# A change to a kernel

A Trainium2 kernel in raw Bass. Each change is traced through the code before it is run; then its result is given, and at the end why.

## The inputs

From the reference program:

~~~python
D_MODEL = 1024
BATCH = 1
SEQ = 512
DEPTH = 2
HEAD_DIM = 64
A_Q_HEADS = 8
A_KV_HEADS = 2
WINDOW = 128
ROPE_DIM = HEAD_DIM // 4
ROPE_THETA = 500000.0
B_HEADS = 4
B_DK = 64
B_DV = 64
C_HEADS = 4
C_DK = 64
C_DV = 64
CONV_WIDTH = 4
CHUNK = 64
D_FF = -(-8 * D_MODEL // (3 * 256)) * 256
D_MIX = A_Q_HEADS * HEAD_DIM + B_HEADS * B_DV + C_HEADS * C_DV
C_CONV_CH = C_HEADS * (2 * C_DK + C_DV)
IN_SIZES = (A_Q_HEADS * HEAD_DIM, A_KV_HEADS * HEAD_DIM, A_KV_HEADS * HEAD_DIM,
            B_HEADS * B_DK, B_HEADS * B_DK, B_HEADS * B_DV, B_HEADS * B_DV,
            C_CONV_CH, C_HEADS * C_DV, C_HEADS, C_HEADS)
D_IN = sum(IN_SIZES)
NORM_EPS = 1e-6
SSD_EXPAND = 2
SSD_INNER = SSD_EXPAND * D_MODEL
SSD_HEAD_DIM = 64
SSD_HEADS = SSD_INNER // SSD_HEAD_DIM
SSD_GROUPS = 4
SSD_STATE = 128
SSD_CONV = 5
SSD_CHUNK = 128
SSD_CONV_CH = SSD_INNER + 2 * SSD_GROUPS * SSD_STATE
DIFF_HEAD_DIM = 64
DIFF_HEADS = D_MODEL // (2 * DIFF_HEAD_DIM)
Q_BLOCK = 128
def setup_inputs(seed=0):
    out = dict(first_inputs(seed))
    for name, value in second_inputs(seed + 1).items():
        if name != "x":
            out[name + "_2"] = value
    return out
def setup_inputs(seed=0):
    import zlib
    import numpy as np
    out = dict(_drawn_inputs(seed))
    spreads = {}
    factors = {'attn_q_norm': 8.0,
     'attn_k_norm': 8.0,
     'attn_sinks': 8.0,
     'hgrn_out_norm': 6.538,
     'gdn_out_norm': 8.0,
     'norm_ffn': 2.742,
     'mem_2': 6.445,
     'conv_b_2': 64.0,
     'd_skip_2': 200.0,
     'ssd_norm_w_2': 200.0,
     'diff_lam_2': 8.0,
     'diff_norm_w_2': 64.0,
     'w_mem_kv_2': 6.172,
     'w_br_cross_2': 6.148,
     'gate_b_2': 8.0,
     'ln_g_2': 3.986,
     'ln_b_2': 3.894}
    for name, (base, spread) in spreads.items():
        noise = np.random.default_rng([zlib.crc32(name.encode()), seed]).standard_normal(out[name].shape)
        drawn = base * np.exp(spread * noise) if base else spread * noise
        out[name] = __import__('jax').numpy.asarray(drawn.astype(out[name].dtype))
    for name, factor in factors.items():
        out[name] = (out[name] * factor).astype(out[name].dtype)
    return out
~~~

## The kernel

This version passes the check below. Parts that the changes do not touch are left out, as marked.

~~~python
import math
from contextlib import ExitStack
import concourse.bass as bass
from concourse import mybir
F32 = mybir.dt.float32
F32R = mybir.dt.float32r
I32 = mybir.dt.int32
ALU = mybir.AluOpType
ACT = mybir.ActivationFunctionType
AX = mybir.AxisListType.X
D = 1024
S = 512
# ... lines 13 to 18 left out
ARENA = 25732
SLACK = 1.5
STEPS = 3
C1 = dict(nmix=0, nffn=8, adab=16, lb0=64, lb1=66, conv=68, gain=92)
# ... lines 23 to 34 left out
class Sem:
    def __init__(self, handle):
        self.handle, self.n = handle, 0
    def up(self, by=1):
        self.n += by
        return self.handle, by
# ... lines 41 to 46 left out
    def then_inc(self, sem, by):
        return self
# ... lines 49 to 55 left out
class Engine:
    def __init__(self, name, e, done):
        self.name, self.e, self.done, self.known = name, e, done, {}
        self.t = 0.0
    def wait_ge(self, *marks):
        for mark in marks:
            if mark is not None and self.known.get(mark[0], 0) < mark[1]:
                self.e.wait_ge(mark[0].handle, mark[1])
                self.known[mark[0]] = mark[1]
    def now(self):
        return (self.done, self.done.n) if self.done.n else None
    def own(self):
        if self.done.n:
            self.wait_ge((self.done, self.done.n))
class Tensor(Engine):
    def mm(self, o, pairs):
        for i, (l, r) in enumerate(pairs):
# ... lines 73 to 75 left out
        ins.then_inc(*self.done.up())
        return self.now()
    def tr(self, o, i, ident):
        self.e.transpose(o, i, ident).then_inc(*self.done.up())
        self.t += 0.11
        return self.now()
class Vector(Engine):
    def tt(self, o, a, b, op, par=False):
        if not par:
            self.own()
        self.e.tensor_tensor(o, a, b, op).then_inc(*self.done.up())
        return self.now()
    def ts(self, o, a, s1, s2, op0, op1=None, par=False):
        if not par:
            self.own()
        if op1 is None:
            self.e.tensor_scalar(o, a, s1, None, op0).then_inc(*self.done.up())
        else:
            self.e.tensor_scalar(o, a, s1, s2, op0, op1).then_inc(*self.done.up())
        return self.now()
    def stt(self, o, a, s1, b, op0, op1, par=False):
        if not par:
            self.own()
        self.e.scalar_tensor_tensor(out=o, in0=a, scalar=s1, in1=b, op0=op0, op1=op1).then_inc(*self.done.up())
        return self.now()
    def red(self, o, a, op, par=False):
        if not par:
            self.own()
        self.e.tensor_reduce(o, a, AX, op).then_inc(*self.done.up())
        return self.now()
    def rec(self, o, a, par=False):
        if not par:
            self.own()
        self.e.reciprocal(o, a).then_inc(*self.done.up())
        return self.now()
    def cp(self, o, a, par=False):
        if not par:
            self.own()
        self.e.tensor_copy(o, a).then_inc(*self.done.up())
        return self.now()
    def zero(self, o):
# ... lines 117 to 122 stand in the diff
        self.e.tensor_tensor_scan(o, a, b, 0.0, ALU.mult, ALU.add).then_inc(*self.done.up())
        return self.now()
    def pred(self, o, mask, a):
        self.e.copy_predicated(o, mask, a).then_inc(*self.done.up())
        return self.now()
    def bn_stats(self, o, a):
        self.own()
        self.e.bn_stats(o, a).then_inc(*self.done.up())
        return self.now()
    def bn_aggr(self, o, a):
        self.own()
        self.e.bn_aggr(o, a).then_inc(*self.done.up())
        return self.now()
class Scalar(Engine):
    def act(self, o, a, f, scale=1.0, bias=None, acc=None, par=False):
        if not par:
            self.own()
        kw = dict(scale=scale)
        if bias is not None:
            kw["bias"] = bias
        if acc is not None:
            kw["accum_out"] = acc
        self.e.activation(o, a, f, **kw).then_inc(*self.done.up())
        return self.now()
    def cp(self, o, a, par=False):
        return self.act(o, a, ACT.Copy, par=par)
class Dma(Engine):
    def move(self, sem, out, in_):
        if sem.n:
            self.wait_ge((sem, sem.n))
        self.e.dma_start(out, in_).then_inc(*sem.up(16))
# ... lines 154 to 165 left out
    def __init__(self, key, w, n0, nw, kt, x, ev, nt=4, by_token=True, ns=512, ready=(), before=None, after=None,
                 fence=False, ks=KS, m0=0, pool="gemm", cost_ev=(0.7, 0)):
        self.key, self.w, self.n0, self.nw, self.kt, self.x, self.ev = key, w, n0, nw, kt, x, ev
        self.nt, self.by_token, self.ns, self.ready = nt, by_token, ns, ready
        self.before, self.after, self.fence = before or {}, after or {}, fence
# ... lines 171 to 176 left out
class Ada:
    def __init__(self, l, nb, scr, last=None):
        self.key, self.l, self.nb, self.scr, self.fence, self.cost = ("ada", l, nb), l, nb, scr, False, 0
# ... lines 180 to 192 left out
def lookahead(group, warm):
    held = {n: group[n][1].cost for n in range(warm)}
    nxt, out = warm, []
    for n in range(len(group)):
        now, used = [], sum(held.values())
        while nxt < len(group):
# ... lines 199 to 205 left out
            now.append(nxt)
            nxt += 1
        held.pop(n)
        out.append(now)
    return out
def program(nc, T, out):
    ctx = ExitStack()
    with ctx:
        def sb(name, shape, dt=F32):
            return ctx.enter_context(nc.sbuf_tensor(name, shape, dt))
# ... lines 216 to 220 left out
        cst = sb("cst", [128, K_NF])
        X = sb("X", [128, 4, D])
        with nc.sbuf_tensor("HTh", [128, 8, S], F32R) as hh, nc.sbuf_tensor("HTl", [128, 8, S], F32R) as hl:
            HT = (hh, hl)
        HF = sb("HF", [128, 2, 4096])
        SPL = [(sb(f"sph{i}", [128, KS, 512], F32R), sb(f"spl{i}", [128, KS, 512], F32R)) for i in range(NSP)]
        RG = [sb(f"ring{i}", [128, KS, 512]) for i in range(RING)]
        with nc.sbuf_tensor("arena_r", [128, ARENA], F32R) as ARr:
            pass
        AR = sb("arena", [128, ARENA])
        c2 = sb("c2", [128, NC2])
        r2 = sb("r2", [128, NR2])
        c1s = sb("c1", [128, 2, NC1])
        modt = sb("modt", [128, 2, 48])
        r1 = r2[:, 0:NR1]
# ... lines 236 to 241 stand in the diff
        Gd = nc.dram_tensor("gd", (4, 128, 3072), F32, kind="Internal").ap()
        Dg = nc.dram_tensor("dgd", (4, 128, 1024), F32, kind="Internal").ap()
        Cg = nc.dram_tensor("cgd", (4, 128, 1024), F32, kind="Internal").ap()
        GTd = nc.dram_tensor("gtd", (2, 2048), F32, kind="Internal").ap()
        KVd = nc.dram_tensor("kvd", (2, 128, 4096), F32, kind="Internal").ap()
        Xd = nc.dram_tensor("xd", (128, 4, 1024), F32, kind="Internal").ap()
        banks = [ctx.enter_context(nc.psum_tensor(f"ps{i}", [128, 512], F32)) for i in range(8)]
        pe_done, dve_done, act_done, pool_done, sp_done = [sem(n) for n in (
            "pe_done", "dve_done", "act_done", "pool_done", "sp_done")]
# ... lines 251 to 257 left out
        at = Marks()
        bank_of, plans = {}, {}
# ... lines 260 to 272 left out
        def ar(off, *shape, of=None):
            n = 1
            for s in shape:
                n *= s
            assert off + n <= ARENA, (off, n)
            v = (AR if of is None else of)[:, off:off + n]
            if len(shape) == 2:
                v = v.rearrange("p (a b) -> p a b", a=shape[0])
            elif len(shape) == 3:
                v = v.rearrange("p (a b c) -> p a b c", a=shape[0], b=shape[1])
            return v
        def take(pe, key, pool="side"):
# ... lines 285 to 290 left out
        def weave(q, phase, main, sides, gates=()):
# ... lines 292 to 331 left out
            while "main" not in over:
# ... lines 333 to 337 left out
                for _ in range(STEPS):
                    who = pick([(d, n) for d, n in can() if d <= q.t + SLACK])
                    if who is None:
# ... lines 341 to 347 left out
        def group(name, items, warm=0):
            g = dict(items=items, warm=warm, ahead=lookahead(items, warm), base=len(order))
            for n, (kind, b, k0) in enumerate(items):
# ... lines 351 to 376 left out
        def act_ready(a, c):
# ... lines 378 to 381 left out
            hi, _ = halves_of(c["ws"], b.ks, b.nw)
            at["hi", c["id"]] = a.cp(hi, ring(c), par=True)
            if b.cost == 2:
                a.wait_ge(*[at[k] for k in (b.ready(c["k0"]) if callable(b.ready) else b.ready)], spare(c["xs"]))
                hi, _ = halves_of(c["xs"], b.ks, b.ns)
                at["xhi", c["id"]] = a.cp(hi, x_of(c), par=True)
        def dve_ready(v, c):
            b = c["b"]
            if c["kind"] == "ada":
                acc = b.scr[0]
# ... lines 392 to 404 left out
            hi, lo = halves_of(c["ws"], b.ks, b.nw)
            v.wait_ge(at["hi", c["id"]])
            at["lo", c["id"]] = at["ring_read", c["id"]] = v.tt(lo, ring(c), hi.bitcast(F32), ALU.subtract, par=True)
            if b.cost == 2:
                hi, lo = halves_of(c["xs"], b.ks, b.ns)
# ... lines 410 to 416 left out
        def main_pe(pe, name):
            g = groups[name]
            for n in range(len(g["items"])):
# ... lines 420 to 422 left out
                if c["kind"] == "ada":
                    if k0 + KS == 8:
                        bank = take(pe, b.key)
                        pe.wait_ge(at["adasum", b.l, b.nb])
                        acc = b.scr[0]
                        if b.nb // 2 in (2, 5):
                            pe.mm(bank[:, :], [(ones, acc)])
                        else:
                            for j in range(4):
                                pe.mm(bank[:, j:j + 1], [(acc[:, j * 128:(j + 1) * 128], ones[:, 0:1])])
                        at["ada", b.l, b.nb] = pe.now()
                    at["run", c["id"]] = pe.now()
# ... lines 435 to 444 left out
                elif callable(b.ready):
                    pe.wait_ge(*[at[k] for k in b.ready(k0)])
                elif k0 == 0:
                    pe.wait_ge(*[at[k] for k in b.ready])
                for m in range(b.nt):
# ... lines 450 to 464 left out
                    ins.then_inc(*pe.done.up())
                    if k0 + b.ks == b.kt:
                        at[b.key, m] = pe.now()
                    if m == b.nt - 1:
                        at["run", c["id"]] = pe.now()
                    d, a = b.cost_ev if k0 + b.ks == b.kt else (0, 0)
                    yield (load_d * (m == 0) + d, load_d * (m == 0) + a)
        def main_of(q, name):
            g = groups[name]
            for n in range(len(g["items"])):
# ... lines 475 to 488 left out
                for m in range(b.nt):
                    if k0 + b.ks == b.kt and q.name in b.ev:
# ... lines 491 to 496 left out
                        if (c0 or not b.pairs) and freed is not None:
# ... lines 498 to 503 left out
        def ada_dve(v, b):
            c1 = c1s[:, b.l, :]
            row, part = b.scr[1], b.nb // 2
# ... lines 507 to 517 left out
            at["mod", b.l, b.nb] = v.now()
        def ada_pool(p, b):
            row, part = b.scr[1], b.nb // 2
# ... lines 521 to 529 left out
        def rstd_dve(v, key, buf, scale, eps):
            at[key, "ms"] = v.ts(buf, buf, scale, eps, ALU.mult, ALU.add)
            v.wait_ge(at[key, "root"])
            at[key, "rstd"] = v.rec(buf, buf)
        def rstd_act(a, key, buf):
            a.wait_ge(at[key, "ms"])
            at[key, "root"] = a.act(buf, buf, ACT.Sqrt)
# ... lines 537 to 539 left out
        def start_sp(s):
# ... lines 541 to 543 left out
            at["in", "x"] = s.move(ld["x"], X[:, :, :], T["x"].rearrange("o (m p) d -> p (o m) d", p=128))
            at["in", "pos"] = s.move(ld["pos"], pos[:, :], T["pos"])
        def start_pool(p):
            at["in", "nf"] = p.move(ld["nf"], NF, T["cst"][:, K_NF:NK])
        def start_act(a):
            a.wait_ge(at["in", "c"])
            at["cond"] = a.act(cond, cc, ACT.Tanh, scale=0.5)
            a.wait_ge(at["in", "cst"], at["in", "nf"])
            for i, src in enumerate((ident, NF, NB)):
# ... lines 553 to 558 stand in the diff
            v.wait_ge(at["in", "c1"])
        def start_pe(pe):
            pe.wait_ge(at["in", "cst"])
        def angles_pe(pe, l):
            for _ in range(4):
                yield (2, 0)
            yield (0, 2)
        def angles_dve(v, l):
# ... lines 567 to 569 left out
            for which, (n, o, kf) in enumerate(((8, 0, K_F8), (32, 16, K_F32))):
                ang, rn = [sm[:, 120 + 128 * i:120 + 128 * i + 4 * n].rearrange("p (m n) -> p m n", m=4) for i in range(2)]
                v.tt(ang, bc(cst[:, kf:kf + n], 1, 4), bc(pf[:, 4 * which:4 * which + 4], 2, n), ALU.mult)
                for cos in (1, 0):
                    dst = tabs[:, :, o + (0 if cos else n):o + (0 if cos else n) + n]
                    v.ts(rn, ang, 1.0 / TWO_PI, 0.25 * cos, ALU.mult, ALU.add)
                    v.ts(rn, rn, MAGIC, None, ALU.add)
                    v.ts(rn, rn, -MAGIC, None, ALU.add)
# ... lines 578 to 580 left out
                    v.ts(dst, dst, math.pi / 2 * cos, None, ALU.add)
                    at["angles"] = v.ts(dst, dst, 3.1415925, -3.1415925, ALU.min, ALU.max)
# ... lines 583 to 590 left out
        xn = ar(0, 4, 1024)
        def norm0(q):
# ... lines 593 to 597 left out
            elif q.name == "act":
                norm_squares(q, key, [("in", "x")] * 4)
                yield
                rstd_act(q, key, sm[:, 600:604])
                yield
                norm_scale(q, key)
                yield
            elif q.name == "dve":
                yield
                q.wait_ge(at[key, "square", 3])
                rstd_dve(q, key, sm[:, 600:604], 1.0 / D, 1e-6)
# ... lines 609 to 619 stand in the diff
                a.wait_ge(at[marks[m]])
                at[key, "square", m] = a.act(j, X[:, m, :], ACT.Square, acc=sm[:, 600 + m:601 + m])
        def norm_scale(a, key):
            a.wait_ge(at[key, "rstd"])
# ... lines 624 to 633 stand in the diff
                pe.wait_ge(*[at[x] for x in marks])
# ... lines 635 to 673 stand in the diff
        HFf = HF.rearrange("p a b -> p (a b)")
        def hf(off, a, b):
            return HFf[:, off:off + a * b].rearrange("p (a b) -> p a b", a=a)
        QK, QKT, AV, PT = ar(0, 4, 640), ar(2560, 5, 512), ar(5120, 4, 128), ar(5632, 4, 512)
        BQ, Zb, BV, BG, KT, E_, XL = [ar(O_HG + 1024 * i, 1024) for i in range(7)]
# ... lines 679 to 682 left out
        CIN = [X.rearrange("p m a -> p (m a)")[:, 516 * i:516 * i + 516] for i in range(6)]
# ... lines 684 to 689 left out
        def ht_ready(key, ks):
            return lambda k0: [(key, "hth", k0 + ks - 1), (key, "htl", k0 + ks - 1)]
        def mix_blocks(l):
# ... lines 693 to 745 left out
            w_in = [Block(("q", l, j), W, 256 * j, 256, 8, HT, dict(dve=q_dve(j)), ready=HTR, **by4) for j in range(2)]
            w_in.append(Block(("kvb", l), W, 512, 256, 8, HT, dict(act=kv_act), ready=HTR, **by4))
            w_in += [Block(("hzb", l, i), W, 768 + 256 * i, 256, 8, HT, dict(act=hz_act((BQ3, Z3)[i])), nt=2, by_token=False,
                           ready=HTR, **by4) for i in range(2)]
            w_in += [Block(("c", l, 2 * nb), W, 1792 + 256 * nb, 256, 8, HT, dict(act=conv_act(2 * nb)), nt=2, by_token=False,
                           ready=HTR, **by4) for nb in range(3)]
            w_in += [Block(("cgb", l, m0), W, 2560, 264, 8, HT, dict(act=cg_act), nt=2, m0=m0, ready=HT2, pool="main")
                     for m0 in (0, 2)]
            w_in += [Block(("hvb", l, i), W, 1280 + 256 * i, 256, 8, HT, dict(act=hv_act((BV3, BG3)[i])), ready=HTR, **by4)
# ... lines 755 to 782 left out
        def mem_dve(v, l):
            yield
            v.wait_ge(at["memhi", l])
            at["memlo", l] = v.tt(MTS[1], MT_, MTS[0].bitcast(F32), ALU.subtract)
# ... lines 787 to 850 left out
        def att_act(a, l):
# ... lines 852 to 864 left out
            for n in range(10):
# ... lines 866 to 872 left out
                if n < 8:
# ... lines 874 to 878 left out
                    for h in range(4):
                        at["exps", l, n] = a.act(SC[:, h, 0:kw], SC[:, h, 0:kw], ACT.Exp, bias=mx[:, h:h + 1],
                                                 acc=su[:, h:h + 1], par=True)
# ... lines 882 to 1158 left out
        def finish_dve(v, l, which, m, o, ss, gate):
            v.wait_ge(at[(which, l, m), "root"])
# ... lines 1161 to 1206 left out
        def gdn_pe(pe, l):
# ... lines 1208 to 1220 left out
            for m in range(4):
# ... lines 1222 to 1227 left out
                ins.then_inc(*pe.done.up())
# ... lines 1229 to 1333 left out
        def gdn_act(a, l):
# ... lines 1335 to 1354 left out
            for m in range(4):
                at["csq", l, m] = a.act(SQC[:, m, :], TOK[:, m, 0:512], ACT.Square, par=True)
                a.wait_ge(at["g5", l, m])
                for h in range(4):
                    t = a.act(G5[:, m, h * 128:(h + 1) * 128], bank_of["g5", l, m][:, h * 128:(h + 1) * 128], ACT.Exp,
                              bias=Gn[:, 4 * m + h:4 * m + h + 1], par=True)
# ... lines 1361 to 1365 left out
            for m in range(4):
                yield
                for half in range(2):
                    k = 4 - 2 * half
                    a.wait_ge(at["tr_t", l, m, half])
# ... lines 1371 to 1381 left out
        def inv_act(a, l):
# ... lines 1383 to 1390 left out
            for half in range(2):
                a.wait_ge(at["qt_t", l, half])
# ... lines 1393 to 1560 left out
        def back_pool(p, l):
            p.wait_ge(at["vn_t", l, 3], at["mv_stored", l])
            at["xback", l] = p.move(ld["xback"], X[:, :, :], Xd)
# ... lines 1564 to 1570 left out
        def residual(l, g, scr, gt):
            key = ("res", l, g)
            def ev(nb):
                def dve(v, m, p):
                    tmp = scr[:, (m % 2), :]
                    v.wait_ge(at[key, "gate"])
                    t = v.tt(tmp, p, gt[:, nb * 512:(nb + 1) * 512], ALU.mult)
                    xx = X[:, m, nb * 512:(nb + 1) * 512]
# ... lines 1579 to 1583 left out
        def residual_pool(p, l, g, gt, marks):
            p.wait_ge(*[at[x] for x in marks], at["gt", l, g])
            at[("res", l, g), "gate"] = p.move(ld["gtrow" if g == 0 else "gtrow2"], gt,
                                               GTd[l, g * 1024:g * 1024 + 1024].partition_broadcast(128))
        def ffn_blocks(l):
# ... lines 1589 to 1602 left out
            for nb in range(6):
                nw = min(512, FF - nb * 512)
                out.append(Block(("gate", l, nb), T["w_gate"][l], nb * 512, nw, 8, HT, dict(act=gate_act(4 * nb)), nt=nw // 128,
                                 by_token=False, ready=HTR))
                out.append(Block(("up", l, nb), T["w_up"][l], nb * 512, nw, 8, HT, dict(dve=up_dve(4 * nb)), nt=nw // 128,
                                 by_token=False, ready=HTR))
            rs = residual(l, 1, ar(11264, 2, 512), ar(12288, 1024))
            def gate_row(p):
                residual_pool(p, l, 1, ar(12288, 1024), [(("up", l, 5), 1)])
# ... lines 1612 to 1615 left out
        def ada_chunks(which, off):
            scr = [ar(off + 512 * i, 512) for i in range(4)]
            out = []
            for n, (l, nb) in enumerate(which):
                out.append(Ada(l, nb, scr[n % 3:n % 3 + 1] + scr[3:], ("ada",) + which[n - 3] if n > 2 else None))
            return chunks(out)
        def plan_first(l):
# ... lines 1623 to 1633 left out
            up, down = ffn_blocks(l)
            up, down = chunks(up), chunks(down)
            if l == 0:
                up = braid(up, ada_chunks([(0, 10), (0, 11)] + [(1, nb) for nb in range(12)], 14336))
            group(("ffn", l), up + down, 3)
            then["mix", l] = ("ffn", l)
            then["ffn", l] = ("proj", 0) if l else ("mix", 1)
        def first(q, l):
            k = ("mix", l)
            old = [("in", "x")] * 4 if l == 0 else [(("res", 0, 1), "x", m) for m in range(4)]
            if q.name == "pool":
                q.wait_ge(at[("down", 0, 1), 3] if l else None)
                at["r1", l] = q.move(ld["r1"], r1, T["r1"][l].partition_broadcast(128))
                q.wait_ge(*[at[x] for x in old])
                at["xsave", l] = q.move(ld["xsave"], Xd, X[:, :, :])
# ... lines 1649 to 1651 left out
            mods = modt[:, l, :]
            scr = ar(4096, 2, 512)
            def mod_marks(nb):
                return lambda k: [("mod", l, nb + k // 4), ("mod", l, nb + 2 + k // 4)]
            if q.name == "dve":
                q.wait_ge(at["r1", l])
                q.ts(hw1, c1s[:, l, C1["conv"]:C1["conv"] + 24], 0.5, None, ALU.mult)
# ... lines 1659 to 1661 left out
                    norm_dve(q, k)
                ht_dve(q, k, mods[:, 8:16], mods[:, 0:8], scr)
            elif q.name == "act":
                q.wait_ge(at["r1", l])
                if l == 0:
# ... lines 1667 to 1675 stand in the diff
                norm_dve(q, k)
# ... lines 1677 to 1685 stand in the diff
        BT = X[:, 0:2, :].rearrange("p a (b c) -> p (a b) c", c=512)
        CTt = X[:, 2:4, :].rearrange("p a (b c) -> p (a b) c", c=512)
        BTK = ar(16384, 4, 512)
        STt = ar(18432, 4, 512)
        R4 = 20480
        NCV = 7
# ... lines 1692 to 1704 left out
        BL = ar(R4 + 2176, 4, 64)
# ... lines 1706 to 1711 left out
        def proj_blocks(l):
# ... lines 1713 to 1724 left out
            def stores(dst, n0, kind, n):
                def act(a, m, p):
                    i = (n + m) % 3
                    g = STG[:, i, :]
                    if kind == "silu":
                        a.wait_ge(at["stg", l, n + m - 3] if n + m > 2 else None)
                        at["stg_a", l, n + m] = a.act(g, p, ACT.Tanh, scale=0.5)
                    else:
                        a.wait_ge(at["stg_v", l, n + m])
                        at["stg_a", l, n + m] = a.act(g, g, ACT.Tanh, scale=0.5)
                def dve(v, m, p):
                    i = (n + m) % 3
                    g = STG[:, i, :]
                    if kind == "silu":
                        v.wait_ge(at["stg_a", l, n + m])
                        t = v.stt(g, g, 1.0, p, ALU.add, ALU.mult)
                        at["stg_d", l, n + m] = v.ts(g, g, 0.5, None, ALU.mult)
                    else:
# ... lines 1743 to 1745 left out
                        at["stg_d", l, n + m] = v.ts(g, g, 1.0, 0.5, ALU.mult, ALU.add) if False else v.ts(
# ... lines 1747 to 1759 left out
            def gate_free(nb):
                def before(v):
                    at["gateb_free", l, nb] = v.now()
                return before
            def z_ev(g):
                def act(a, m, p):
                    n = 4 * g + m
                    a.wait_ge(at["yz", l, n - 3] if n > 2 else at["stg", l, (39, 37, 38)[n]])
                    t = at["zs", l, n] = a.act(STG[:, n % 3, :], p, ACT.Silu, par=True)
                    return t
# ... lines 1770 to 1793 left out
            out = [Block(("dtb", l), W, 5120, 64, 8, HT, dict(dve=dt_dve), ready=HTR)]
            n = 0
            for i, nb in enumerate((4, 5, 0, 1, 2, 3)):
                out.append(Block(("x", l, nb), W, 2048 + nb * 512, 512, 8, HT, dict(act=x_act(4 * i)), by_token=False, ready=HTR,
                                 cost_ev=(0, 0.6)))
                out.append(Block(("gl", l, i), W, 11328 + i * 512, 512, 8, HT, stores(Gd, i * 512, "sig", n), ready=HTR,
                                 before=dict(pool=gate_in_pool(i), dve=gate_free(i)), cost_ev=(1.3, 0.7)))
                n += 4
            for nb in range(2):
                out.append(Block(("dg", l, nb), W, 8256 + nb * 512, 512, 8, HT, stores(Dg, nb * 512, "silu", n), ready=HTR, cost_ev=(1.3, 0.7)))
                n += 4
            for nb in range(2):
                out.append(Block(("cg", l, nb), W, 10304 + nb * 512, 512, 8, HT, stores(Cg, nb * 512, "silu", n), ready=HTR, cost_ev=(1.3, 0.7)))
                n += 4
            for nb in range(4):
                out.append(Block(("z", l, nb), W, nb * 512, 512, 8, HT, z_ev(nb), ready=HTR, cost_ev=(0.7, 0.7)))
            for nb in range(2):
                out.append(Block(("dq", l, nb), W, 5184 + nb * 512, 512, 8, HT, dict(act=raw_act(8 * nb)), ready=HTR, cost_ev=(0, 0.6)))
                out.append(Block(("dk", l, nb), W, 6208 + nb * 512, 512, 8, HT, dict(act=raw_act(8 * nb + 4)), ready=HTR, cost_ev=(0, 0.6)))
# ... lines 1813 to 1866 left out
        def ssd_pe(pe, l):
# ... lines 1868 to 1878 left out
            for n in range(34):
                for d, tri in enumerate((U, Lr)):
# ... lines 1881 to 1888 left out
                    if n < 32:
# ... lines 1890 to 1900 left out
                        ins.then_inc(*pe.done.up())
# ... lines 1902 to 1915 left out
        def ssd_act(a, l):
# ... lines 1917 to 1934 left out
            for n in range(34):
                for d in range(2):
                    if n < 32:
# ... lines 1938 to 1941 left out
                        for h in range(4):
                            t = a.act(ES[n % 2][:, d, h, :], bank[:, h * 128:(h + 1) * 128], ACT.Exp,
                                      bias=BL[:, m, h0 + h:h0 + h + 1], par=True)
# ... lines 1945 to 2101 left out
        def branch(l, which, w, kt, x, bufs, marks, scaled):
# ... lines 2103 to 2108 left out
            def pool_before(p):
# ... lines 2110 to 2120 left out
                p.wait_ge(*[at["stg", l, 8 * which + j] for j in range(8)], *[at[x] for x in marks])
# ... lines 2122 to 2241 left out
        def diff_act(a, l):
# ... lines 2243 to 2245 left out
            for n in range(36):
# ... lines 2247 to 2250 left out
                if n < 32:
                    i = n % 3
                    mn = mx_d[:, n % 4, :]
                    for c in range(2):
                        a.wait_ge(at["dmax", l, n], at["wt_t", l, n - 3] if n >= 3 else at["turned", l, 1])
                        at["dexp", l, n] = at["free", ("ds", l, n, c)] = a.act(
                            PB[:, i, c * 512:c * 512 + 512], bank_of["ds", l, n, c][:, :], ACT.Exp, scale=0.125,
                            bias=mn[:, c:c + 1], acc=su_d[:, n % 4, c:c + 1], par=True)
# ... lines 2259 to 2280 left out
        def dnorm_act(a, l):
            gain = c2[:, C2["diff"]:C2["diff"] + 1]
            for nb in range(2):
# ... lines 2284 to 2290 left out
                for k in (4 * nb, 4 * nb + 2):
                    for kk in (k, k + 1):
                        a.wait_ge(at["yd_t", l, kk], at["so", l, nb])
                        at["ydn", l, kk] = at["free", ("ydt", l, kk)] = a.act(YD[:, kk, :], bank_of["ydt", l, kk][:, :], ACT.Copy,
                                                                             scale=gain, par=True)
                    yield
        def dnorm_dve(v, l):
            li = 0.8 - 0.6 * math.exp(-0.3 * l)
            o3 = OD.rearrange("p m (h d) -> p m h d", h=8)
            for nb in range(2):
# ... lines 2301 to 2304 left out
                rstd_dve(v, ("so", l, nb), so[:, nb, :], 1.0 / 128, 1e-5)
                at["so", l, nb] = v.ts(so[:, nb, :], so[:, nb, :], 1.0 - li, None, ALU.mult)
# ... lines 2307 to 2325 left out
        def cross_pe(pe, l, i):
            PX, PXT, _, _ = cross_bufs(i)
# ... lines 2328 to 2350 left out
        def cross_dve(v, l, i):
            PX, PXT, mx, su = cross_bufs(i)
            for m in (i, i + 2):
                for g in range(2):
# ... lines 2355 to 2358 left out
                    at["csub", l, m] = at["free", ("cs", l, m, g)] = v.tt(PX[:, 2 * g:2 * g + 2, :], w, bc(mx[:, 2 * g:2 * g + 2], 2, 256),
                                                                         ALU.subtract)
# ... lines 2361 to 2363 left out
                v.rec(su, su)
# ... lines 2365 to 2376 left out
        def cross_act(a, l, i):
            PX, PXT, _, _ = cross_bufs(i)
            for m in (i, i + 2):
                a.wait_ge(at["csub", l, m])
                at["cexp", l, m] = a.act(PX, PX, ACT.Exp, scale=1.0 / 16, par=True)
# ... lines 2382 to 2405 left out
        MVr = sm[:, 544:552].rearrange("p (m s) -> p m s", m=4)
        NMR = sm[:, 552:556]
# ... lines 2408 to 2421 left out
        def mgt_dve(v, l):
            for k in range(0, 8, 2):
                for kk in (k, k + 1):
                    v.wait_ge(at["mgth", l, kk])
                    at["mgtl", l, kk] = at["free", ("mgt", l, kk)] = v.tt(
                        MGT[1][:, kk, :], bank_of["mgt", l, kk][:, :], MGT[0][:, kk, :].bitcast(F32), ALU.subtract, par=True)
                yield
        def out_blocks(l):
            def scale_dve(v, m):
# ... lines 2431 to 2439 stand in the diff
                    v.wait_ge(at["xback2", l])
                    t = v.stt(xx, xx, ALPHA, p, ALU.mult, ALU.add)
# ... lines 2442 to 2454 stand in the diff
            return [Block(("o", l, nb), T["w_out_2"][l], nb * 512, 512, 8, MGT, ev(nb),
                          ready=lambda k0: [("mgth", l, k0 + 1), ("mgtl", l, k0 + 1)],
                          after=dict(dve=lambda v: scale_dve(v, 3), act=lambda a: scale_act(a, 3)) if nb else None)
                    for nb in range(2)]
        def plan_second(l):
# ... lines 2460 to 2465 left out
        def second_sides(q, l):
# ... lines 2467 to 2476 left out
            half = pass_steps(16)
            passes = {0: [("conv0", 99), ("conv1", 99), ("ssd", unit(18))], half: ("ssd", unit(34))}
# ... lines 2479 to 2513 left out
            gate(b2 - 4, "cross_t", 99)
            b3 = slot_after(k, (("br", l, 2), 1))
            gate(b3, "mgt", 2)
            gate(b3 + 8, "mgt", 99)
            return out
# ... lines 2519 to 2525 stand in the diff
                    q.wait_ge(at[("wo", 1, 1), 3])
                    layer_in(q, 0)
                q.wait_ge(*[at[x] for x in (old if l == 0 else [("x_out", 0, m) for m in range(4)])])
                at["xsave2", l] = q.move(ld["xsave"], Xd, X[:, :, :])
            elif q.name == "dve":
                q.wait_ge(at["c2", l], at["r2", l])
                ht_dve(q, k, gain, bias, scr)
                q.ts(hw2, c2[:, 0:144], 0.5, None, ALU.mult)
                for z in CV:
                    q.zero(z[:, 0:2])
# ... lines 2536 to 2542 stand in the diff
            weave(q, k, main(q, k), second_sides(q, l) + [("rest", rest, (), 0)] * l, second_gates(l))
            if l and q.name == "dve":
                for _ in finish_x(q, 1):
                    pass
        def rest_pe(pe, l):
            for _ in range(4):
                yield (2.4, 0)
        def finish_x(v, l):
            v.wait_ge(at["lng", l], at["lnb", l])
            for m in range(4):
                v.wait_ge(at["xnorm", l, m], None if l else at[("proj", 1), "htt", 7])
                v.tt(X[:, m, :], X[:, m, :], LNG, ALU.mult, par=True)
                at["x_out", l, m] = v.tt(X[:, m, :], X[:, m, :], LNB, ALU.add)
# ... lines 2556 to 2588 left out
        def sp_program(e):
# ... lines 2590 to 2600 left out
            for m in range(4):
                s.wait_ge(at["x_out", 1, m])
                s.move(out_stored[m], out.rearrange("o (m p) d -> p (o m) d", p=128)[:, m, :], X[:, m, :])
# ... lines 2604 to 2606 left out
        at.counting = False
# ... lines 2608 to 2637 left out
def layout(i):
# ... lines 2639 to 2644 left out
    for l in range(2):
        conv = a["gdn_conv_w"][l].reshape(4, 6, 128).transpose(2, 1, 0).reshape(128, 24)
        hg, gd = a["hgrn_out_norm"][l], a["gdn_out_norm"][l]
        gain = np.stack([np.tile(hg, 2)] * 2 + [np.tile(gd, 2)] * 2, 1)
        c1.append(np.concatenate([cols(a["norm_mix"][l]), cols(a["norm_ffn"][l]), cols(a["ada_b"][l]),
                                  cols(a["hgrn_lb_logits"][0]), cols(a["hgrn_lb_logits"][1]), conv, gain], 1))
# ... lines 2651 to 2658 left out
    o.update(c1=np.stack(c1), r1=np.stack(r1), c2=np.stack(c2), r2=np.stack(r2), gtb=np.stack(gtb))
# ... lines 2660 to 2684 left out
~~~

## The check

Each version is built for the chip and then run in the instruction-level simulator with its race detector on. The run must end, and the outputs must be finite and agree with the reference within bounds. A version can fail by a data race, a semaphore race, a deadlock, NaN or inf, wrong values, a read of memory that it has not written, or a refusal by the build. The simulator fills memory that was never written with NaN and refuses most reads of bytes that still belong to an earlier tile.

## Change 1, to the kernel above

~~~diff
--- before.py
+++ after.py
@@ -117,6 +117,8 @@
         self.own()
         self.e.memset(o, 0.0).then_inc(*self.done.up())
         return self.now()
+    def fill(self, o, x):
+        self.e.memset(o, x).then_inc(*self.done.up())
     def scan(self, o, a, b, par=False):
         if not par:
             self.own()
@@ -236,6 +238,7 @@
         NFr = [sb(f"nfr{i}", [128, 128], F32R) for i in range(3)]
         zero = NFr[0][0:1, 1:2]
         sm = sb("sm", [128, 608])
+        eps = sb("eps", [128, 2])
         tabs = sb("tabs", [128, 4, 80])
         pos = sb("pos", [128, 8], I32)
         Zd = nc.dram_tensor("zd", (4, 128, 2048), F32, kind="Internal").ap()
@@ -553,6 +556,9 @@
                 a.cp(NFr[i][:, :], src, par=True)
             at["nfr"] = a.now()
         def start_dve(v):
+            for i, x in enumerate((1e-6, 1e-5)):
+                v.fill(eps[:, i:i + 1], x)
+            at["eps"] = v.now()
             v.wait_ge(at["cond"], at["in", "c"])
             v.stt(cond, cond, 1.0, cc, ALU.add, ALU.mult)
             v.ts(cond, cond, 0.5, None, ALU.mult)
@@ -609,11 +615,20 @@
                 yield
                 for m in (0, 2):
                     at[key, "xn", m] = q.ts(xn[:, m, :], X[:, m, :], sm[:, 600 + m:601 + m], None, ALU.mult, par=m > 0)
+                at[key, "xn", "half"] = q.now()
                 yield
         def norm_act(a, key, marks):
-            norm_squares(a, key, marks)
-            rstd_act(a, key, sm[:, 600:604])
-            norm_scale(a, key)
+            j = ar(ARENA - 1024, 1024)
+            a.wait_ge(at["eps"])
+            for m in range(4):
+                ss = sm[:, 600 + m:601 + m]
+                a.wait_ge(at[marks[m]])
+                a.act(j, X[:, m, :], ACT.Square, acc=ss)
+                at[key, "root", m] = a.act(ss, ss, ACT.Sqrt, scale=1.0 / D, bias=eps[:, 0:1])
+            a.wait_ge(at[key, "rstd", 0])
+            at[key, "xn", 1] = a.act(xn[:, 1, :], X[:, 1, :], ACT.Copy, scale=sm[:, 601:602], par=True)
+            a.wait_ge(at[key, "rstd", 3])
+            at[key, "xn", 3] = a.act(xn[:, 3, 512:1024], X[:, 3, 512:1024], ACT.Copy, scale=sm[:, 603:604], par=True)
         def norm_squares(a, key, marks):
             j = ar(ARENA - 1024, 1024)
             for m in range(4):
@@ -624,10 +639,13 @@
             for m in (1, 3):
                 at[key, "xn", m] = a.act(xn[:, m, :], X[:, m, :], ACT.Copy, scale=sm[:, 600 + m:601 + m], par=m > 1)
         def norm_dve(v, key):
-            v.wait_ge(at[key, "square", 3])
-            rstd_dve(v, key, sm[:, 600:604], 1.0 / D, 1e-6)
+            v.wait_ge(at[key, "root", 2])
+            at[key, "rstd", 0] = v.rec(sm[:, 600:603], sm[:, 600:603])
             for m in (0, 2):
                 at[key, "xn", m] = v.ts(xn[:, m, :], X[:, m, :], sm[:, 600 + m:601 + m], None, ALU.mult, par=m > 0)
+            v.wait_ge(at[key, "root", 3])
+            at[key, "rstd", 3] = v.rec(sm[:, 603:604], sm[:, 603:604], par=True)
+            at[key, "xn", "half"] = v.ts(xn[:, 3, 0:512], X[:, 3, 0:512], sm[:, 603:604], None, ALU.mult)
         def ht_pe(pe, key, src, marks):
             for k in range(8):
                 bank = take(pe, (key, "ht", k))
@@ -635,39 +653,30 @@
                 for m in range(4):
                     t = pe.tr(bank[:, m * 128:(m + 1) * 128], src[:, m, k * 128:(k + 1) * 128], ident)
                 at[key, "htt", k] = t
-        def ht_act(a, key, scale, bias, scr, marks=None):
+        def ht_act(a, key, scale, bias, marks=None):
             for k in range(8):
                 if k == 4:
                     warm_up(a, key, 2, 3)
-                f = scr[:, k % 2, :]
-                if k % 2:
-                    bank = bank_of[key, "ht", k]
-                    a.wait_ge(at[key, "htt", k], at[key, "htl", k - 2] if k > 1 else None)
-                    if scale is None:
-                        t = a.cp(f, bank[:, :], par=k > 1)
-                    else:
-                        a.wait_ge(*[at[x] for x in marks(k)])
-                        t = a.act(f, bank[:, :], ACT.Identity, scale=scale[:, k:k + 1], bias=bias[:, k:k + 1], par=k > 1)
-                    at["free", (key, "ht", k)] = t
-                    a.wait_ge(t)
+                bank, hi = bank_of[key, "ht", k], HT[0][:, k, :]
+                a.wait_ge(at[key, "htt", k])
+                if scale is None:
+                    at[key, "hth", k] = a.cp(hi, bank[:, :], par=True)
                 else:
-                    a.wait_ge(at[key, "htf", k])
-                at[key, "hth", k] = a.cp(HT[0][:, k, :], f, par=True)
+                    a.wait_ge(*[at[x] for x in marks(k)])
+                    at[key, "hth", k] = a.act(hi, bank[:, :], ACT.Identity, scale=scale[:, k:k + 1], bias=bias[:, k:k + 1], par=True)
         def ht_dve(v, key, scale, bias, scr):
             for k in range(8):
                 if k == 4:
                     warm_up(v, key, 2, 3)
-                f = scr[:, k % 2, :]
-                if k % 2 == 0:
-                    bank = bank_of[key, "ht", k]
-                    v.wait_ge(at[key, "htt", k], at[key, "htl", k - 2] if k > 1 else None)
-                    if scale is None:
-                        t = v.cp(f, bank[:, :], par=k > 1)
-                    else:
-                        t = v.ts(f, bank[:, :], scale[:, k:k + 1], bias[:, k:k + 1], ALU.mult, ALU.add, par=k > 1)
-                    at[key, "htf", k] = at["free", (key, "ht", k)] = t
+                f, bank = scr[:, k % 2, :], bank_of[key, "ht", k]
+                v.wait_ge(at[key, "htt", k])
+                if scale is None:
+                    f = bank[:, :]
+                else:
+                    v.ts(f, bank[:, :], scale[:, k:k + 1], bias[:, k:k + 1], ALU.mult, ALU.add)
                 v.wait_ge(at[key, "hth", k])
-                at[key, "htl", k] = v.tt(HT[1][:, k, :], f, HT[0][:, k, :].bitcast(F32), ALU.subtract, par=True)
+                at[key, "htl", k] = at["free", (key, "ht", k)] = v.tt(
+                    HT[1][:, k, :], f, HT[0][:, k, :].bitcast(F32), ALU.subtract, par=scale is None)
         O_ATT, O_HG, O_C = 0, 7680, 7680 + 9344
         O_MIX = O_C + 516 + 3072 + 1024
         MIX = ar(O_MIX, 8, 512)
@@ -1667,9 +1676,9 @@
                     warm_up(q, k, 0, 2)
                 else:
                     norm_act(q, k, old)
-                ht_act(q, k, mods[:, 8:16], mods[:, 0:8], scr, mod_marks(0))
+                ht_act(q, k, mods[:, 8:16], mods[:, 0:8], mod_marks(0))
             elif q.name == "pe":
-                ht_pe(q, k, xn, [(k, "xn", m) for m in range(4)])
+                ht_pe(q, k, xn, [(k, "xn", m) for m in (0, 1, 2, "half", 3)])
             weave(q, k, main(q, k), mixers(q, l), mix_gates(l))
             k = ("ffn", l)
             if q.name == "dve":
@@ -1677,9 +1686,9 @@
                 ht_dve(q, k, mods[:, 32:40], mods[:, 24:32], scr)
             elif q.name == "act":
                 norm_act(q, k, [(("res", l, 0), "x", m) for m in range(4)])
-                ht_act(q, k, mods[:, 32:40], mods[:, 24:32], scr, mod_marks(6))
+                ht_act(q, k, mods[:, 32:40], mods[:, 24:32], mod_marks(6))
             elif q.name == "pe":
-                ht_pe(q, k, xn, [(k, "xn", m) for m in range(4)])
+                ht_pe(q, k, xn, [(k, "xn", m) for m in (0, 1, 2, "half", 3)])
             weave(q, k, main(q, k), [])
         XS = ar(0, 4, 4, 512)
         Y = ar(8192, 4, 4, 512)
@@ -2431,9 +2440,13 @@
                 v.wait_ge(at["sd", l, m])
                 v.rec(MVr[:, m, 1:2], MVr[:, m, 1:2])
                 at["ln", l, m] = v.stt(NMR[:, m:m + 1], MVr[:, m, 0:1], -1.0, MVr[:, m, 1:2], ALU.mult, ALU.mult)
+                if m == 3:
+                    x = X[:, m, 0:512]
+                    at["xnorm", l, "half"] = v.ts(x, x, MVr[:, m, 1:2], NMR[:, m:m + 1], ALU.mult, ALU.add)
             def scale_act(a, m):
                 a.wait_ge(at["ln", l, m])
-                at["xnorm", l, m] = a.act(X[:, m, :], X[:, m, :], ACT.Identity, scale=MVr[:, m, 1:2], bias=NMR[:, m:m + 1])
+                x = X[:, m, 512 if m == 3 else 0:1024]
+                at["xnorm", l, m] = a.act(x, x, ACT.Identity, scale=MVr[:, m, 1:2], bias=NMR[:, m:m + 1])
             def ev(nb):
                 def dve(v, m, p):
                     xx = X[:, m, nb * 512:(nb + 1) * 512]
@@ -2442,13 +2455,13 @@
                     v.bn_stats(BS[:, m, nb, :], xx)
                     if nb:
                         v.bn_aggr(MVr[:, m, :], BS[:, m, :, :])
-                        at["var", l, m] = v.ts(MVr[:, m, 1:2], MVr[:, m, 1:2], 1e-5, None, ALU.add)
+                        at["var", l, m] = v.now()
                         if m:
                             scale_dve(v, m - 1)
                     return t
                 def act(a, m, p):
                     a.wait_ge(at["var", l, m])
-                    at["sd", l, m] = a.act(MVr[:, m, 1:2], MVr[:, m, 1:2], ACT.Sqrt)
+                    at["sd", l, m] = a.act(MVr[:, m, 1:2], MVr[:, m, 1:2], ACT.Sqrt, bias=eps[:, 1:2])
                     if m:
                         scale_act(a, m - 1)
                 return dict(dve=dve, act=act) if nb else dict(dve=dve)
@@ -2519,7 +2532,7 @@
         def second(q, l):
             k = ("proj", l)
             scr = ar(0, 2, 512)
-            old = [(("res", 1, 1), "x", m) for m in range(4)] if l == 0 else [("xnorm", 0, m) for m in range(4)]
+            old = [(("res", 1, 1), "x", m) for m in range(4)] if l == 0 else [("xnorm", 0, m) for m in (0, 1, 2, "half", 3)]
             gain, bias = (None, None) if l == 0 else [c2[:, C2[n]:C2[n] + 8] for n in ("lng", "lnb")]
             if q.name == "pool":
                 if l == 0:
@@ -2536,7 +2549,7 @@
                     at["cv0", l] = q.zero(z[:, 514:516])
             elif q.name == "act":
                 q.wait_ge(at["c2", l], at["r2", l])
-                ht_act(q, k, gain, bias, scr, lambda k: [])
+                ht_act(q, k, gain, bias, lambda k: [])
             elif q.name == "pe":
                 ht_pe(q, k, X, old)
             rest = side(q, pe=rest_pe, dve=finish_x)(q, 0)
~~~

### Trace

1. The hunks, in order.
- `Vector.fill`: a memset that increments `dve_done`, with no `own()`.
- `eps = sb("eps", [128, 2])`: 8 bytes per partition.
- `start_dve`: two fills, mark `at["eps"]`.
- `norm0` (dve): mark `("xn","half")` set to `q.now()`.
- `norm_act`: Square, then Sqrt with `bias=eps[:, 0:1]` per m; writes `xn[:,1,:]` and `xn[:,3,512:1024]`.
- `norm_dve`: reciprocals of `sm[:,600:603]` and `sm[:,603:604]`; writes `xn` rows 0, 2 and `xn[:,3,0:512]`.
- `ht_act`: reads every PSUM bank k and writes `HT[0]` directly; drops `scr`.
- `ht_dve`: reads every bank k, writes `scr[:, k % 2, :]` and `HT[1]`, frees the bank.
- `first`: PE marks become `(0,1,2,"half",3)`.
- `scale_dve`/`scale_act`: row 3 of `X` split at column 512.
- `ev`: the `+1e-5` moves into the Sqrt's `bias=eps[:, 1:2]`.
- `second`: `old` gains `("xnorm",0,"half")`.

2. `eps`. DVE writes columns 0 and 1, and `at["eps"]` is count 2 if these are its first increments. `norm_act` opens with `a.wait_ge(at["eps"])`. Its first call is ("ffn", 0), since `norm0` serves ("mix", 0) with the old routines. The read of `eps[:, 1:2]` in `out_blocks` comes later on the same ACT queue, behind that wait. Both columns are written before their first read. The two memsets touch disjoint words.

3. `norm_act` and `norm_dve`, m = 0 to 3. Each `a.act` without `par` calls `own()`, so Square m waits for Sqrt m-1, which also orders the writes of `j`. Sqrt m waits for the accumulator in `ss`. The value is sqrt(ss/1024 + 1e-6), as before. DVE waits on `root 2`, a count that covers roots 0 and 1, then inverts columns 600 to 602. ACT meanwhile works on column 603 only. `ts` m=0 calls `own()`, so it follows the reciprocal; m=2 sits behind that wait. `v.rec(sm[:,603:604], par=True)` follows `wait_ge(root 3)`, and the "half" `ts` calls `own()`. ACT waits `rstd 0` before reading column 601 and `rstd 3` before 603. Can the waits form a cycle? ACT issues all four roots before its first wait on DVE, so none forms. `xn[:,3,0:512]` and `xn[:,3,512:1024]` together cover row 3.

4. `ht_pe` marks. For ("mix", 0), `norm0` defines `"half"` as the count after row 2, and `norm_scale` defines rows 1 and 3. For ("mix", 1) and ("ffn", l), step 3 defines all five. PE waits for all of them before each group of four transposes into `bank`, then sets `htt k`.

5. The readers of bank k. Before the change one engine read each bank: `if k % 2:` ACT, `if k % 2 == 0:` DVE. Now both read it. ACT: `a.wait_ge(at[key, "htt", k])`, then `a.act(hi, bank[:, :], ACT.Identity, ...)`. DVE: `v.wait_ge(at[key, "htt", k])`, then, when `scale` is given, `v.ts(f, bank[:, :], ...)`. The line `v.wait_ge(at[key, "hth", k])` comes after that `ts`.

6. Is DVE's `ts` on bank k ordered against ACT's activation on bank k? Run ("mix", 0), where `scale = mods[:, 8:16]`.
- k=0: ACT waits `htt 0` and `mod_marks(0)(0)` = mod (0,0), (0,2), marks set by `ada_dve` earlier on DVE. DVE waits `htt 0` and its own count. Neither waits for the other's read of bank 0.
- k=3: DVE knows `hth 2` from the trip before; that is ACT's count before its bank 3 read. ACT waits `htt 3` and the same mod marks. Again no edge.
- k=4: both call `warm_up(…, 2, 3)`, whose lines are left out. Waits there can only name earlier instructions than the two reads that follow.
- k=7: DVE knows `hth 6`; ACT waits `htt 7`, mod (0,1), (0,3). Even if the bank was freed through `htl` of an earlier trip, that mark precedes both reads.

Both instructions read all 128 partitions and 512 columns of one `[128, 512]` fp32 tensor, a whole bank, and both are released by the same PE increment.

7. Do two reads conflict? The Trainium skill, page PSUM — Partial Sum Buffer, states that any two different engines on the same bank and quadrant at once raise a collision error, ScalarE read against VectorE read included, and that colliding readers mostly get wrong data. Its rule is to guard PSUM with semaphores by bank. So the pair in step 6 is an unordered bank conflict. It stands at all eight k in ("mix", l), ("ffn", l) and ("proj", 1).

8. The `scale is None` case, ("proj", 0). DVE's only read is the `tt`, after `wait_ge(hth k)`, so ACT's read has ended. That `tt` has one PSUM input and one SBUF input, within the same page's limit of one PSUM tensor input. This path is ordered.

9. Freeing and `scr`. `free` is the `tt` that follows `hth k` and, by `own()` when scaled, the `ts`, so PE's next write of the bank follows both readers. The removed `htl k-2` waits guarded `scr`; now only DVE touches `scr`, and `ts` k calls `own()`, covering `tt` k-1 and k-2. Overwriting `HT[0]` is gated by `htt k` through `norm`'s marks; the lines for earlier readers of `HT` are left out. ACT already wrote the F32R `HT[0]` by Copy; Identity from PSUM into it is new, and the Trainium skill does not say whether that output form is refused. Numerically `lo = f - hi` still gives hi + lo = f.

10. `out_blocks`. `at["var"] = v.now()` is the `bn_aggr` count, and ACT waits for it before Sqrt(var + 1e-5). At m=3, DVE's `ts` calls `own()`, so it follows `stt` into `NMR` and the `bn_stats` reads; ACT writes columns 512 to 1023 after `ln 3`. The halves are disjoint. In `finish_x`, `v.tt(X[:, 3, :], …, par=True)` reads the DVE half: for l=0 it waits `htt 7`, which follows the "half" mark through PE; for l=1 the `own()` of the add at m=0 covers it.

11. Weighing. The norm rewrite, `eps` and the row split close on quoted waits. The open fault is step 6: DVE's `ts` and ACT's activation read the same PSUM bank with no semaphore between them, on every schedule, first at ("mix", 0), k=0, early in the run. A build refusal of the Identity into F32R would come sooner but nothing printed supports it. The remaining doubt is whether the detector counts a read against a read on one bank. The forecast is a data race, as a PSUM bank conflict.

Verdict before the run: it fails with a data race (chance of passing: 22 in 100).

### Result

The version failed with a data race.

~~~text
PsumBankConflict: PSUM bank conflict (core 0): DVE READ(ps4) and the earlier Activation READ(ps4) both use PSUM bank 4, partitions 0-31, and nothing orders them: the earlier instruction is Activation instruction #13 and engine DVE is only synchronized with Activation instructions through #12.
Prior Instruction I-28629 : ACT Activation wait:S[pe_done]>=20 out=[dt.float32r@HTh_set:[[4096, 128], [1, 512]]] in=[dt.float32@ps4_set:[[512, 128], [1, 512]], dt.float32@modt_set:[[96, 128], [1, 1]], dt.float32@modt_set+8:[[96, 128], [1, 1]], 0] func=ActivationFunctionType.Identity  update:S[act_done]++1
Current Instruction I-20184 : DVE TensorScalarPtr wait:S[dve_done]>=50 out=[dt.float32@arena_set+4096:[[25732, 128], [1, 512]]] in=[dt.float32@ps4_set:[[512, 128], [1, 512]], dt.float32@modt_set+8:[[96, 128], [1, 1]], dt.float32@modt_set:[[96, 128], [1, 1]]] op0=AluOpType.mult reverse0=False op1=AluOpType.add reverse1=False apply_transpose=False is_tensor_scalar_addr=False is_scalar_tensor_tensor=False is_tensor_tensor_scan=False negate_second_output=False  update:S[dve_done]++1
~~~

## Trying a fix

Step 6 found this fault. Bank 4 (`ps4`) is bank k=0 of ("mix", 0): Activation #13 writes `HTh` offset 0, DVE's `ts` writes `arena` offset 4096, `scr[:, 0, :]`. DVE knows Activation only through #12; `hth k` must be awaited before `ts`.

~~~diff
--- before.py
+++ after.py
@@ -670,10 +670,9 @@
                     warm_up(v, key, 2, 3)
                 f, bank = scr[:, k % 2, :], bank_of[key, "ht", k]
-                v.wait_ge(at[key, "htt", k])
+                v.wait_ge(at[key, "htt", k], at[key, "hth", k])
                 if scale is None:
                     f = bank[:, :]
                 else:
                     v.ts(f, bank[:, :], scale[:, k:k + 1], bias[:, k:k + 1], ALU.mult, ALU.add)
-                v.wait_ge(at[key, "hth", k])
                 at[key, "htl", k] = at["free", (key, "ht", k)] = v.tt(
                     HT[1][:, k, :], f, HT[0][:, k, :].bitcast(F32), ALU.subtract, par=scale is None)
~~~

DVE's first read of every bank now follows ACT's read, in the scaled and the unscaled calls. `ht_act` waits for PE and earlier mod marks, not for `htl`, so the moved wait closes no cycle. No increment or space is added, and `free` still follows both readers. The run stopped early, so a later fault in the norm, the row split or a left-out line could still show; this is the smaller likelihood. Chance of passing: 85 in 100.

The patched version passed the check.

The run confirms that the moved wait orders the two reads in every scaled trip; the patched version was not run on a chip. This cures the fault and gives up only the overlap of both reads of one bank. "`hth k` must be awaited before `ts`" is too strong: ACT waiting for the `ts` would also order the pair. The forecast's "closes no cycle" passed over `warm_up`, whose lines are left out.

## Why change 1 failed

The rule comes from the Trainium skill, page PSUM — Partial Sum Buffer: two engines may not use one bank and quadrant at once, read against read included. In the original kernel `if k % 2:` and `if k % 2 == 0:` gave each bank one reader. A chip would be harmed when the reads overlap: that page reports a collision error and mostly wrong read data.

The trace in hindsight. Steps 5 to 7 decided it: step 6 found the missing edge, and its pair is the reported one. One sentence of step 3 is false, though harmless: ACT does not issue all four roots before its first wait on DVE, since `norm_act` calls `a.wait_ge(at["eps"])` and, before each Square, `a.wait_ge(at[marks[m]])`, all DVE counts; DVE sets these marks before its waits on the roots, so they close no cycle. The result settles both doubts of step 11: the detector counts read against read on one bank, and the build accepted the Identity into F32R. Step 8's ordering of the `scale is None` path stays in the patched version. Step 6 at k=4 rested on the left-out `warm_up`; step 2's placing of `norm0` and step 9's earlier readers of `HT` also rested on left-out lines. The run of the patched version showed no second fault.

To carry over. When a change lets two engines access the same 32-partition quadrant of one PSUM bank, reads included, check that a chain of waits starts one access only after the other has completed; a common wait on the producing transpose does not order two readers.
